# A change to a kernel

A Trainium2 kernel in Tile. Each change is traced through the code before it is run; then its result is given, and at the end why.

## The inputs

From the reference program:

~~~python
D_MODEL = 1024
BATCH = 1
SEQ = 1024
DEPTH = 2
RNN_WIDTH = 1024
RNN_BLOCKS = 16
RNN_CONV = 4
LRU_C = 8.0
NSA_HEADS = 16
NSA_KV_HEADS = 4
HEAD_DIM = 64
GQA_REP = NSA_HEADS // NSA_KV_HEADS
CMP_BLOCK = 32
CMP_STRIDE = 16
CMP_HIDDEN = 128
SLC_BLOCK = 64
SLC_TOPK = 4
WINDOW = 256
Q_CHUNK = 64
FORCE_BONUS = 1.0e4
ROPE_THETA = 500000.0
ROPE_DIM = HEAD_DIM // 4
SC_WIDTH = D_MODEL
SC_CONV = 3
D_FF = 2816
FFN_CONV = 3
EPS = 1e-6
NEG = -1e30
AB_SPLITS = (RNN_WIDTH, RNN_WIDTH, NSA_HEADS * HEAD_DIM) + (NSA_KV_HEADS * HEAD_DIM,) * 6 + (3 * NSA_HEADS,)
AB_IN = sum(AB_SPLITS)
AB_MIX = RNN_WIDTH + NSA_HEADS * HEAD_DIM
kernel_name = 'hybrid_rglru_nsa_shortconv_trunk'
~~~

The reference program's inputs, by name, type and shape:

~~~text
x: float32 [1, 1024, 1024]
c: float32 [1, 1024]
mod_w: float32 [2, 1024, 6144]
mod_b: float32 [2, 6144]
norm_mix_pre: float32 [2, 1024]
norm_mix_post: float32 [2, 1024]
norm_ffn_pre: float32 [2, 1024]
norm_ffn_post: float32 [2, 1024]
ab_w_in: float32 [1, 1024, 4656]
ab_conv_w: float32 [1, 4, 1024]
ab_conv_b: float32 [1, 1024]
lru_w_r: float32 [1, 16, 64, 64]
lru_b_r: float32 [1, 1024]
lru_w_i: float32 [1, 16, 64, 64]
lru_b_i: float32 [1, 1024]
lru_lam: float32 [1, 1024]
cmp_pe_k: float32 [1, 32, 64]
cmp_pe_v: float32 [1, 32, 64]
cmp_wk1: float32 [1, 2048, 128]
cmp_wk2: float32 [1, 128, 64]
cmp_wv1: float32 [1, 2048, 128]
cmp_wv2: float32 [1, 128, 64]
ab_w_out: float32 [1, 2048, 1024]
sc_w_in: float32 [1, 1024, 3072]
sc_conv_w: float32 [1, 3, 1024]
sc_conv_b: float32 [1, 1024]
sc_w_out: float32 [1, 1024, 1024]
ffn_w_gate: float32 [2, 1024, 2816]
ffn_w_up: float32 [2, 1024, 2816]
ffn_conv_w: float32 [2, 3, 2816]
ffn_conv_b: float32 [2, 2816]
ffn_w_down: float32 [2, 2816, 1024]
~~~

## The kernel

This version passes the check below. Parts that the changes do not touch are left out, as marked.

~~~python
import math
from contextlib import ExitStack
import itertools
import numpy as np
import concourse.bass as bass
import concourse.tile as tile
from concourse import mybir
from concourse._compat import with_exitstack
import concourse._compat as _compat
def _warn_once_fixed(msg, *args, **kwargs):
    kwargs.pop("level", None)
    pass
_compat.warn_once_per_call_stack = _warn_once_fixed
_compat.log.warn_once_per_call_stack = _warn_once_fixed
try:
    import concourse.bass as _b
    _b.log.warn_once_per_call_stack = _warn_once_fixed
except Exception:
    pass
FT = mybir.dt.float32
FR = mybir.dt.float32r
BF = mybir.dt.bfloat16
AF = mybir.ActivationFunctionType
OP = mybir.AluOpType
AX = mybir.AxisListType
PSUM = bass.MemoryType.PSUM
DRAM = bass.MemoryType.DRAM
T = 1024
D = 1024
NT = 8
NH = 16
NG = 4
HD = 64
FF = 2816
NF = FF // 128
NCMP = 64
NBLK = 16
NEG = -1e30
LRU_C = 8.0
EPS = 1e-6
def _col_layout():
    lay, off = {}, 0
    for name, n in (("c", 8), ("mod_b0", 48), ("mod_b1", 48),
                    ("mix_pre0", 8), ("mix_pre1", 8), ("mix_post0", 8), ("mix_post1", 8),
                    ("ffn_pre0", 8), ("ffn_pre1", 8), ("ffn_post0", 8), ("ffn_post1", 8),
                    ("ab_cw", 32), ("ab_cb", 8), ("b_r", 8), ("b_i", 8), ("lam", 8),
                    ("pe_k", 16), ("pe_v", 16), ("sc_cw", 24), ("sc_cb", 8),
                    ("ffn_cw0", 66), ("ffn_cw1", 66), ("ffn_cb0", 22), ("ffn_cb1", 22),
                    ("ident", 128), ("wk2", 128), ("wv2", 64),
                    ("tkc", 96), ("rst", 96), ("cmask", 512), ("win", 384)):
        lay[name] = (off, n)
        off += n
    return lay, off
COL, NCOL = _col_layout()
N_SMALL, N_MID = COL["wk2"][0], COL["win"][0]
def _unit_order():
    order = []
    def mod(i, *vs):
        return [("mod", i, v, k) for v in vs for k in range(8)]
    for k in range(8):
        order += [("modk", k, h) for h in range(2)]
        order += [("ab", j) for j, after in zip((24, 25, 36), (0, 1, 2)) if after == k]
    later = mod(0, 2, 4, 3)
    ab = [("ab", 28), ("ab", 29), ("k1", 0), ("k1", 1)]
    ab += [("ab", j) for j in (26, 27, 32)] + [("v1", 0), ("v1", 1)]
    ab += [("ab", j) for j in (33, 16, 17, 18, 19, 20, 21, 22, 23, 34, 35)]
    ab += [("ab", 0), ("ab", 8)]
    for j in range(7):
        ab += [("ab", j + 1), ("lru", j), ("ab", 9 + j)]
    ab += [("lru", 7), ("ab", 30), ("ab", 31)]
    for n, u in enumerate(ab):
        order.append(u)
        if u[0] == "ab" and later and n > 0:
            order.append(later.pop(0))
    order.extend(later)
    for g in range(4):
        order += [("abo", 2 * g), ("abo", 2 * g + 1), ("abo", 8 + 2 * g), ("abo", 9 + 2 * g)]
    def ffn(i, mods):
        for c in range(NF // 2 + 1):
            if c < NF // 2:
                for f in (2 * c, 2 * c + 1):
                    order.extend([("fg", i, f), ("fu", i, f)])
                    if mods and f > 1:
                        order.append(mods.pop(0))
            if c == NF // 2:
                order.extend(mods)
                order.extend(("fd", i, f) for f in range(NF - 4, NF))
            elif 0 < c < NF // 2 - 1:
                order.extend([("fd", i, 2 * c - 2), ("fd", i, 2 * c - 1)])
                if mods:
                    order.append(mods.pop(0))
    ffn(0, mod(0, 5) + mod(1, 1, 0))
    mods = mod(1, 2, 4, 3)
    for c in range(5):
        if c < 4:
            for j in (2 * c, 2 * c + 1):
                for k in (1, 2, 0):
                    order.append(("sc", 8 * k + j))
                    if mods:
                        order.append(mods.pop(0))
        if c in (1, 2):
            order.extend([("sco", 2 * c - 2), ("sco", 2 * c - 1)])
        if c == 4:
            order.extend(("sco", j) for j in range(4, 8))
    ffn(1, mod(1, 5))
    return order
UNITS = _unit_order()
GATES = ("ab", 36)
N_FIRST = 19
def _is_raw(u):
    return u[0] in ("mod", "modk", "lru")
def _is_mod(u):
    return u[0] == "mod"
class K:
    def __init__(self, ctx, tc, aps, stop_after=None, dbg=None):
        self.ctx, self.tc, self.nc = ctx, tc, tc.nc
        self.aps = aps
        self.stop_after = stop_after
        self.dbg = dbg or {}
    def pool(self, name, bufs=1, **kw):
        return self.tc.tile_pool(name=name, bufs=bufs, reuse_waits="tile", **kw)
    def col(self, name, j=0, n=1):
        o = COL[name][0] + j
        return self.colt[:, o:o + n]
    def pool_sub(self, out, a, b):
        self.nc.gpsimd.tensor_tensor(out, a, b, op=OP.subtract)
    def pool_add(self, out, a, b):
        self.nc.gpsimd.tensor_tensor(out, a, b, op=OP.add)
    def w_init(self, ns, nw):
        self.ns, self.nw = ns, nw
        self.w_next = 0
        self.w_st, self.w_hl = {}, {}
        self.w_dma_n, self.w_cap = 0, len(UNITS)
        self.w_done = set()
        self.w_split_n = 0
        self.w_used = set()
        self.mod_due = []
    def w_first(self, i):
        return i < N_FIRST and i % (self.n0 + self.ns) < self.n0
    def w_room(self):
        i = self.w_dma_n
        same = [k for k in range(i) if self.w_first(k) == self.w_first(i)]
        n = self.n0 if self.w_first(i) else self.ns
        return len(same) < n or same[-n] in self.w_done
    def w_pump(self, ahead):
        upto = min(len(UNITS), self.w_next + ahead)
        while True:
            moved = False
            while self.w_dma_n < min(len(UNITS), self.w_cap) and self.w_room():
                i = self.w_dma_n
                if self.w_first(i):
                    st = self.p_w0.tile([128, 1024], FT, name="w_st0", bufs=self.n0)
                else:
                    st = self.p_w.tile([128, 1024], FT, name="w_st", bufs=self.ns)
                n = 256 if UNITS[i][0] == "lru" else 1024
                self.nc.sync.dma_start(st[:, :n], self.aps["wu"][i][:, :n])
                self.w_st[i] = st
                self.w_dma_n += 1
                moved = True
            while self.w_split_n < upto and self.w_split_n < self.w_dma_n:
                i = self.w_split_n
                if _is_raw(UNITS[i]):
                    self.w_split_n += 1
                    moved = True
                    continue
                prev = [k for k in range(i) if not _is_raw(UNITS[k])]
                if len(prev) >= self.nw and prev[-self.nw] not in self.w_used:
                    break
                hi = self.p_w.tile([128, 1024], FR, name="w_hi", bufs=self.nw)
                lo = self.p_w.tile([128, 1024], FR, name="w_lo", bufs=self.nw)
                st = self.w_st.pop(i)
                if UNITS[i] == GATES:
                    h3, s3 = (x.rearrange("p (k n) -> p k n", n=128) for x in (hi, st))
                    self.nc.scalar.copy(h3[:, :, :64], s3[:, :, :64])
                    self.pool_sub(h3[:, :, 64:], s3[:, :, :64], h3[:, :, :64].bitcast(FT))
                    self.w_hl[i] = h3
                    self.w_done.add(i)
                    self.w_split_n += 1
                    moved = True
                    continue
                self.nc.scalar.copy(hi, st)
                for c in (slice(0, 512), slice(512, 1024)):
                    self.pool_sub(lo[:, c], st[:, c], hi[:, c].bitcast(FT))
                self.w_hl[i] = (hi.rearrange("p (k n) -> p k n", n=128), lo.rearrange("p (k n) -> p k n", n=128))
                self.w_done.add(i)
                self.w_split_n += 1
                moved = True
            if not moved:
                return
    def w_get(self, want, ahead=3):
        i = self.w_next
        assert UNITS[i] == want, (UNITS[i], want)
        self.w_pump(1)
        self.w_next += 1
        self.w_pump(ahead)
        if _is_raw(UNITS[i]):
            return i, self.w_st[i]
        assert i in self.w_hl, (i, want)
        return i, self.w_hl[i]
    def w_free(self, i, pump=0):
        if _is_raw(UNITS[i]):
            self.w_done.add(i)
            self.w_st.pop(i)
        else:
            self.w_hl.pop(i)
        self.w_used.add(i)
        if pump:
            self.w_pump(pump)
    def mod_unit(self, i, v, k):
        nc = self.nc
        ui, st = self.w_get(("mod", i, v, k))
        if k == 0:
            self.macc = self.new_macc(v)
            nc.vector.tensor_scalar(self.macc, st, self.cact[:, 0:1], None, op0=OP.mult)
        else:
            nc.vector.scalar_tensor_tensor(self.macc, st, self.cact[:, k:k + 1], self.macc, op0=OP.mult, op1=OP.add)
        self.w_free(ui)
        if k == 7:
            macc = self.macc
            def columns():
                m = self.psbig().rearrange("p a (b n) -> p (a b) n", n=128)
                for j in range(8):
                    nc.tensor.transpose(m[:, j, :], macc[:, j * 128:(j + 1) * 128], self.ident)
                mc = self.modc[:, i, v * 8:v * 8 + 8]
                nc.vector.tensor_reduce(mc, m, axis=AX.X, op=OP.add)
                nc.vector.tensor_tensor(mc, mc, self.col(f"mod_b{i}", v * 8, 8), op=OP.add)
            self.mod_due.append(columns)
    def mods_here(self, limit=99):
        n = 0
        while n < limit and self.w_next < len(UNITS) and _is_mod(UNITS[self.w_next]):
            self.mod_unit(*UNITS[self.w_next][1:])
            n += 1
            if n % 8 == 5 and self.mod_due:
                self.mod_due.pop()()
        if self.mod_due:
            self.mod_due.pop()()
    def mod_col(self, gain, i, v):
        c = self.p_sm.tile([128, 8], FT, name="rowc", bufs=2)
        self.nc.vector.scalar_tensor_tensor(c, self.modc[:, i, v * 8:v * 8 + 8], 1.0, self.col(gain, 0, 8), op0=OP.add, op1=OP.mult)
        return c
    def row(self, out, gain, i, v):
        nc = self.nc
        c = self.mod_col(gain, i, v)
        for h in range(2):
            ps = self.ps1()
            for k in range(4):
                nc.tensor.transpose(ps[:, k * 128:(k + 1) * 128], c[:, 4 * h + k:4 * h + k + 1].to_broadcast([128, 128]), self.ident)
            nc.scalar.copy(out[:, h * 512:(h + 1) * 512], ps)
    def rstd(self, x, junk):
        nc = self.nc
        v = self.p_sm.tile([128, 1], FT, name="rs_v", bufs=8)
        nc.scalar.activation(junk, x, AF.Square, accum_out=v)
        nc.vector.tensor_scalar(v, v, 1.0 / D, EPS, op0=OP.mult, op1=OP.add)
        r = self.p_sm.tile([128, 1], FT, name="rs_r", bufs=8)
        nc.gpsimd.tensor_tensor(r, v, self.mhalf, op=OP.pow)
        return r
    def bnd1(self, tt, rowG, src, dst, x, last=False):
        nc = self.nc
        s = slice(tt * 128, (tt + 1) * 128)
        nc.sync.dma_start(x, src[s, :])
        y = self.y[:, tt, :]
        r = self.rstd(y, self.junk())
        nc.vector.tensor_tensor(y, y, rowG, op=OP.mult)
        nc.vector.scalar_tensor_tensor(x, y, r, x, op0=OP.mult, op1=OP.add)
        nc.sync.dma_start(dst[s, :], x)
        if not last:
            r = self.rstd(x, self.junk())
            nc.scalar.activation(y, x, AF.Copy, scale=r)
    def to_h(self, src, half, A, B, tmp, ks=range(8)):
        nc = self.nc
        s = slice(half * 512, (half + 1) * 512)
        for k in ks:
            ps = self.ps1()
            for q in range(4):
                nc.tensor.transpose(ps[:, q * 128:(q + 1) * 128], src(4 * half + q)[:, k * 128:(k + 1) * 128], self.ident)
            hf = tmp()
            nc.vector.tensor_scalar(hf, ps, A[:, k:k + 1], B[:, k:k + 1], op0=OP.mult, op1=OP.add)
            nc.scalar.copy(self.hh[:, k, s], hf)
            if k % 2:
                self.pool_sub(self.hl[:, k, s], hf, self.hh[:, k, s].bitcast(FT))
            else:
                nc.vector.tensor_tensor(self.hl[:, k, s], hf, self.hh[:, k, s].bitcast(FT), op=OP.subtract)
    def proj(self, w, ps, m=128, halves=(0, 1)):
        hi, lo = w
        n = 0
        for k in range(8):
            for st, mv in ((hi, self.hh), (hi, self.hl), (lo, self.hh)):
                for h in halves:
                    self.nc.tensor.matmul(ps[:m, h, :], st[:, k, :m], mv[:, k, h * 512:(h + 1) * 512],
                                          start=(n == 0), stop=(n == 23))
                n += 1
    def down(self, tt, ws, acts, ps):
        n, last = 0, 3 * len(ws) - 1
        s = slice(tt * 128, (tt + 1) * 128)
        for (ah, al), (hi, lo) in zip(acts, ws):
            for st, mv in ((ah, hi), (ah, lo), (al, hi)):
                for h in range(2):
                    self.nc.tensor.matmul(ps[:, h, :], st[:, s], mv[:, 4 * h:4 * h + 4, :],
                                          start=(n == 0), stop=(n == last))
                n += 1
    def y_add(self, tt, ps):
        nc = self.nc
        y = self.y[:, tt, :]
        p = ps.rearrange("p a b -> p (a b)")
        if tt in self.y_has:
            nc.vector.tensor_tensor(y, p, y, op=OP.add)
        else:
            nc.scalar.copy(y, p)
            self.y_has.add(tt)
    def split(self, hi, lo, x, eng="pool", act=True):
        if act:
            self.nc.scalar.copy(hi, x)
        else:
            self.nc.vector.tensor_copy(hi, x)
        if eng == "pool":
            self.pool_sub(lo, x, hi.bitcast(FT))
        else:
            self.nc.vector.tensor_tensor(lo, x, hi.bitcast(FT), op=OP.subtract)
    def run(self):
        nc, tc, ctx, aps = self.nc, self.tc, self.ctx, self.aps
        self.p_c = ctx.enter_context(tc.tile_pool(name="const", bufs=1))
        self.p_sm = ctx.enter_context(tc.tile_pool(name="small", bufs=2))
        self.p_w = ctx.enter_context(tc.tile_pool(name="w", bufs=4))
        self.p_d = ctx.enter_context(tc.tile_pool(name="dram", bufs=1, space=DRAM))
        self.colt = self.p_c.tile([128, N_SMALL], FT, name="colt")
        nc.sync.dma_start(self.colt, aps["cols"][:, :N_SMALL])
        o = COL["ident"][0]
        self.ident = self.colt[:, o:o + 128]
        self.win = self.p_c.tile([128, 384], FT, name="win")
        o = COL["win"][0]
        nc.sync.dma_start(self.win, aps["cols"][:, o:o + 384])
        self.mhalf = self.p_c.tile([128, 1], FT, name="mhalf")
        nc.vector.memset(self.mhalf, -0.5)
        self.modc = self.p_c.tile([128, 2, 48], FT, name="modc")
        self.cact = self.p_c.tile([128, 8], FT, name="cact")
        nc.scalar.activation(self.cact, self.col("c", 0, 8), AF.Silu)
        self.w_init(3, 5)
        self.d_x = [self.p_d.tile([T, D], FT, name=f"d_x{i}") for i in range(3)]
        self.d_q = self.p_d.tile([NH, 2, HD, T], FT, name="d_q")
        self.d_k = self.p_d.tile([2, NG, 2, HD, T], FT, name="d_k")
        self.d_v = self.p_d.tile([2, NG, 128, NT * 2 * HD], FT, name="d_v")
        self.d_pg = self.p_d.tile([NG, NT, 128, 4, NCMP], FT, name="d_pg")
        self.d_rn = self.p_d.tile([8, 128, 2, T], FT, name="d_rn")
        es_h, es_kv = ExitStack(), ExitStack()
        self.mixer_ab_in(es_h, es_kv)
        es_h.close()
        p_y = ctx.enter_context(self.pool("y", side="right"))
        self.y = p_y.tile([128, NT, D], FT, name="y")
        with ExitStack() as es:
            self.attention(es)
        es_kv.close()
        with ExitStack() as es:
            self.rest(es)
        if self.dbg:
            for k, f in self.dbg.items():
                nc.sync.dma_start(aps[k], f(self))
    def mixer_ab_in(self, es, es_kv):
        nc, tc, aps = self.nc, self.tc, self.aps
        p_ps = es.enter_context(self.pool("psA", 4, space=PSUM))
        p_h = es.enter_context(self.pool("hA", side="right"))
        p_ac = es_kv.enter_context(self.pool("attc"))
        self.vcmp = p_ac.tile([128, NG, 2, HD], FR, name="vcmp")
        self.gates = p_ac.tile([128, NT, 48], FT, name="gates")
        self.sel = p_ac.tile([128, NG, NT, NBLK], FT, name="sel")
        self.psbig = lambda: p_ps.tile([128, 2, 512], FT, name="mm")
        self.ps1 = lambda: p_ps.tile([128, 2, 512], FT, name="mm")[:, 0, :]
        self.hh = p_h.tile([128, 8, T], FR, name="hh")
        self.hl = p_h.tile([128, 8, T], FR, name="hl")
        flat = lambda ps: ps.rearrange("p a b -> p (a b)")
        two = ("t1", "t2")
        mkbig = lambda p, two: lambda name, dt=FT: p.tile([128, 1024], dt, name=name, bufs=2 if name in two else 1)
        with self.pool("wkA0") as p:
            xs = []
            xt = p.tile([128, 8, T], FT, name="xt")
            self.new_macc = lambda v: self.p_sm.tile([128, D], FT, name="macc", bufs=1)
            self.p_w0, self.n0 = p, 4
            caps = (0,0,1,2,2,2,2,2)
            for tt in range(NT):
                xs.append(p.tile([128, D], FT, name="xs", bufs=5))
                nc.sync.dma_start(xs[tt], aps["x"][tt * 128:(tt + 1) * 128, :])
                self.w_cap = caps[tt]
                self.w_pump(0)
# ... lines 383 to 386 left out
            A = p.tile([128, 8], FT, name="A0")
# ... lines 388 to 390 left out
            def x_tile(tt):
                x = xs[tt]
                r = self.rstd(x, self.hl[:, tt, :])
                if tt < 5:
                    nc.gpsimd.tensor_scalar(x, x, r, 0.0, op0=OP.mult, op1=OP.add)
                else:
                    nc.vector.tensor_scalar(x, x, r, None, op0=OP.mult)
                psf = xps[tt % 3].rearrange("p a (b n) -> p (a b) n", n=128)
                for k in range(8):
                    nc.tensor.transpose(psf[:, k, :], x[:, k * 128:(k + 1) * 128], self.ident)
                nc.scalar.copy(xt[:, :, tt * 128:(tt + 1) * 128], psf)
            def mod_k(k, h, ui, w):
                st = w.rearrange("p (k n) -> p k n", n=256)
                if h == 0:
                    mas[k] = p.tile([128, 2, 2, 128], FT, name="ma", bufs=4)
# ... lines 406 to 414 left out
                if h == 0:
                    return
                mt = mps[:, k % 2].rearrange("p (a b) -> p a b", a=2)
                for v in range(2):
# ... lines 419 to 425 left out
            def h_k(k):
                sc, sh = A[:, k:k + 1], self.modc[:, 0, k:k + 1]
                hf = p.tile([128, D], FT, name="xs", bufs=5)
                nc.scalar.activation(self.hh[:, k, :], xt[:, k, :], AF.Identity, scale=sc, bias=sh)
                nc.scalar.activation(hf, xt[:, k, :], AF.Identity, scale=sc, bias=sh)
                for s in (slice(0, 512), slice(512, 1024)):
                    self.pool_sub(self.hl[:, k, s], hf[:, s], self.hh[:, k, s].bitcast(FT))
                ks.append(k)
                for want in opened:
                    part(want, k)
            def part(want, k):
                w, ps = opened[want][1:]
                if want == GATES:
                    parts = ((w, self.hh, 128), (w, self.hl, 64))[::1 if k < 7 else -1]
                else:
                    parts = ((w[0], self.hh, 128), (w[1], self.hh, 128), (w[0], self.hl, 128))
                for n, (st, mv, m) in enumerate(parts):
                    for h in range(2):
                        nc.tensor.matmul(ps[:m, h, :], st[:, k, :m], mv[:, k, h * 512:(h + 1) * 512],
                                         start=(k == 0 and n == 0), stop=(k == 7 and n == len(parts) - 1))
            def next_unit():
                u = UNITS[self.w_next]
                ui, w = self.w_get(u, 1)
                if u[0] == "modk":
                    mod_k(u[1], u[2], ui, w)
                else:
                    opened[u] = (ui, w, self.psbig())
                    for k in ks:
                        part(u, k)
# ... lines 455 to 464 left out
        sp8 = p_ac.tile([128, 2, 8], FT, name="sp8")
        spt = p_ac.tile([128, 6, 8], FT, name="spt")
# ... lines 467 to 485 left out
        colt2 = p.tile([128, N_MID - N_SMALL], FT, name="colt2")
        nc.sync.dma_start(colt2, aps["cols"][:, N_SMALL:N_MID])
        def col2(name):
            o, n = COL[name]
            return colt2[:, o - N_SMALL:o - N_SMALL + n]
        due = []
        seq = itertools.count()
        def later(n, f):
            due.append((self.tick + n, next(seq), f))
        def run_due():
            now = sorted(d for d in due if d[0] <= self.tick)
            for d in now:
                due.remove(d)
            for d in now:
                d[2]()
        self.tick = 0
        def unit(want, m=128):
            ui, w = self.w_get(want)
            ps = self.psbig()
            self.proj(w, ps, m)
            self.w_free(ui)
            return ps
        def step():
            self.tick += 1
            run_due()
            self.mods_here()
        KCW = T + 16
        es_r = ExitStack()
        kcp = es_r.enter_context(self.pool("kc"))
        bdk = [p.tile([128, NG, 128], FR, name=f"bdk{b}") for b in range(2)]
        vcmp = self.vcmp
        z = p.tile([128, 128], FT, name="z")
        nc.vector.memset(z, 0.0)
        for b in range(2):
            nc.vector.tensor_copy(bdk[b], z[:, None, :].to_broadcast([128, NG, 128]))
        w2 = {}
        for nm in ("wk2", "wv2"):
            n = COL[nm][1]
            hi, lo = p.tile([128, n], FR, name=nm + "h"), p.tile([128, n], FR, name=nm + "l")
# ... lines 525 to 527 left out
        def kc_unit(b, t):
            if t == 0:
                kcs[b] = []
                for e in range(2):
                    x = kcp.tile([128, NG, KCW], FR, name=f"kc{e}")
                    nc.vector.tensor_copy(x[:, :, T - 1:], z[:, None, :KCW - T + 1].to_broadcast([128, NG, KCW - T + 1]))
                    kcs[b].append(x)
            hi, lo = kcs[b]
# ... lines 536 to 548 left out
        def compress(b):
# ... lines 550 to 553 left out
            ba = p.tile([128, 128], FT, name="cba")
            nc.vector.memset(ba, 0.0)
            n = 0
            for lp in range(16):
                hi, lo = us[lp // 8][1]
                mv = [x[:, :, 2 * lp:2 * lp + 1009:16] for x in kc]
                for st, m in ((hi, mv[0]), (hi, mv[1]), (lo, mv[0])):
                    nc.tensor.matmul(hid.rearrange("p (g n) -> p g n", g=NG), st[:, lp % 8, :], m, start=(n == 0), stop=(n == 47))
                    n += 1
            pe = self.col("pe_k" if b == 0 else "pe_v", 0, 16)
# ... lines 564 to 569 left out
            bs = p.tile([128, 1], FT, name="cbias")
# ... lines 571 to 573 left out
            gh, gl_ = p.tile([128, 256], FR, name="cgh"), p.tile([128, 256], FR, name="cgl")
            self.split(gh, gl_, ge, "dve", act=False)
            def second():
                ps = self.psbig()
                if b == 0:
                    hi, lo = w2["wk2"]
                    o = ps[:, 0, :256]
                    for n, (st, m) in enumerate(((hi, gh), (hi, gl_), (lo, gh))):
                        nc.tensor.matmul(o, st, m, start=(n == 0), stop=(n == 2))
                    o = o.rearrange("p (g n) -> p g n", g=NG)
                    for s in range(2):
                        r = slice(64 * s, 64 * s + 64)
                        nc.scalar.copy(bdk[0][r, :, r], o[r])
                        nc.vector.tensor_tensor(bdk[1][r, :, r], o[r], bdk[0][r, :, r].bitcast(FT), op=OP.subtract)
                else:
                    hi, lo = w2["wv2"]
                    for g in range(NG):
                        sl = slice(g * 64, g * 64 + 64)
                        for n, (st, m) in enumerate(((gh, hi), (gh, lo), (gl_, hi))):
                            nc.tensor.matmul(ps[:64, 0, sl], st[:, sl], m, start=(n == 0), stop=(n == 2))
                    o = ps[:64, 0, :256].rearrange("p (g n) -> p g n", g=NG)
                    for r in (slice(0, 64), slice(64, 128)):
                        nc.scalar.copy(vcmp[r, :, 0], o)
                        nc.vector.tensor_tensor(vcmp[r, :, 1], o, vcmp[r, :, 0].bitcast(FT), op=OP.subtract)
            return second
        def k_unit(b, t):
            ps = unit(("ab", (28 if b == 0 else 32) + t))
            hi, lo = big("t1", FR), big("t2", FR)
            nc.scalar.copy(hi, flat(ps))
            nc.vector.tensor_tensor(lo, flat(ps), hi.bitcast(FT), op=OP.subtract)
            for e, x in enumerate((hi, lo)):
                for s in range(2):
                    nc.sync.dma_start(self.d_k[b, 2 * t + s, e], x[64 * s:64 * s + 64].bitcast(FT))
            step()
# ... lines 608 to 616 left out
        def gates_t():
            ps = self.psbig()
            for tt in range(NT):
                nc.tensor.transpose(ps[:, 0, tt * 64:(tt + 1) * 64], gl[:64, tt * 128:(tt + 1) * 128], self.ident[:64, :64])
            nc.scalar.copy(gates, ps[:, 0, :].rearrange("p (t c) -> p t c", c=64)[:, :, :48])
# ... lines 622 to 636 left out
        cs = rp.tile([128, 2, T], FT, name="cs")
        nc.sync.dma_start(cs, aps["rope"])
        def rope(rows, n):
            xs = []
            for x in range(2):
                a = rp.tile([128, T], FT, name=f"ra{x}")
                b = rp.tile([128, T], FT, name="ru")
# ... lines 644 to 648 left out
            for x in range(2):
                t = rp.tile([128, T], FT, name="rt")
                u = rp.tile([128, T], FT, name="ru")
# ... lines 652 to 654 left out
                hi = rp.tile([128, T], FR, name="rh")
                lo = rp.tile([128, T], FR, name="rl")
# ... lines 657 to 663 left out
        def q_cmp(j, qh, ql):
# ... lines 665 to 673 left out
            def trans():
# ... lines 675 to 683 left out
                mx = p.tile([128, 16], FT, name="cmx")
# ... lines 685 to 688 left out
                sr = p.tile([128, 16], FT, name="csr")
# ... lines 690 to 693 left out
                if j % 2 == 0:
                    imps[g] = p.tile([128, NT, NCMP + 4], FT, name="imp")
                    nc.gpsimd.memset(imps[g], 0.0)
                im = imps[g][:, :, 1:1 + NCMP]
                for s in range(2):
                    nc.vector.tensor_tensor(im, im, s4[:, :, s, :], op=OP.add)
                pg = big("t6")
                g4 = gates.rearrange("p t (h b) -> p t h b", b=3)[:, :, 2 * j:2 * j + 2, 0]
                nc.gpsimd.tensor_tensor(pg.rearrange("p (t s n) -> p t s n", t=NT, s=2), s4,
                                        g4[:, :, :, None].to_broadcast([128, NT, 2, NCMP]), op=OP.mult)
                dst = self.d_pg[g, :, :, 2 * (j % 2):2 * (j % 2) + 2, :].rearrange("t p s n -> p t (s n)")
# ... lines 705 to 708 left out
        def topk(g):
            im = imps[g]
            n = NT - 2
            s = p.tile([128, 5, n, NBLK], FT, name="tk")
            m8 = p.tile([128, n, 8], FT, name="tkm")
            c = p.tile([128, 2, n], FT, name="tkn")
# ... lines 715 to 742 left out
        def flush():
            while due:
                self.tick += 1
                run_due()
# ... lines 747 to 750 left out
            def v_t():
                ps = self.psbig()
                psf = ps.rearrange("p a (b n) -> p (a b) n", n=128)
                for tt in range(NT):
                    nc.tensor.transpose(psf[:, tt, :], vt[:, tt * 128:(tt + 1) * 128], self.ident)
                src = psf.rearrange("p t (g d) -> p g t d", g=2)
                for gg in range(2):
                    vx = mk_vx().rearrange("p (t e d) -> p t e d", t=NT, e=2)
                    nc.scalar.copy(vx[:, :, 0, :], src[:, gg])
                    nc.vector.tensor_tensor(vx[:, :, 1, :], src[:, gg], vx[:, :, 0, :].bitcast(FT), op=OP.subtract)
                    nc.sync.dma_start(self.d_v[b, 2 * t + gg], vx.rearrange("p t e d -> p (t e d)").bitcast(FT))
# ... lines 762 to 772 left out
        def conv(j):
            ps = unit(("ab", j))
            X = flat(ps)
            xc = big("t1")
            cw = lambda k: self.col("ab_cw", k * 8 + j)
            nc.scalar.activation(xc, X, AF.Identity, scale=cw(3), bias=self.col("ab_cb", j))
            for s in (1, 2, 3):
                nc.vector.scalar_tensor_tensor(xc[:, s:], X[:, :T - s], cw(3 - s), xc[:, s:], op0=OP.mult, op1=OP.add)
            xh, xl = big("t2", FR), big("t3", FR)
            self.split(xh, xl, xc)
            step()
            return xc, xh, xl
        def gate(j):
            ps = unit(("ab", 8 + j))
            gg = big("t4")
            nc.scalar.activation(gg, flat(ps), AF.Gelu_apprx_tanh)
            step()
            return gg
        def rnn(j, xc, xh, xl, gg):
            ui, bd = self.w_get(("lru", j))
            bh, bl = p.tile([128, 256], FR, name="bdh", bufs=1), p.tile([128, 256], FR, name="bdl", bufs=1)
# ... lines 794 to 813 left out
            nc.scalar.activation(w, w, AF.Sqrt)
            nc.gpsimd.tensor_tensor(i, i, xc, op=OP.mult)
            nc.vector.tensor_tensor(w, w, i, op=OP.mult)
            nc.vector.tensor_tensor_scan(th, a, w, 0.0, op0=OP.mult, op1=OP.add)
# ... lines 818 to 834 left out
    def att_first(self):
        p = self.p_kv
        self.KV = {}
        self.load_k(0)
        self.order = [(g, qt) for g in range(NG) for qt in ((0, 4, 1, 5, 2, 6, 3, 7) if g < NG - 1 else (0, 4, 5, 1, 6, 2, 7, 3))]
        self.first = self.unit_load(*self.order[0])
    def load_k(self, g):
        ks = []
        for b in range(2):
            t = self.p_kv.tile([128, 2, T], FT, name=f"k{b}", bufs=2 if b == 0 else 1)
            for s in range(2):
                self.nc.sync.dma_start(t[64 * s:64 * s + 64], self.d_k[b, g].rearrange("e d t -> d e t"))
            ks.append(t.bitcast(FR))
        self.KV[g] = [ks, None]
    def load_v(self, g):
        vs = []
        for b in range(2):
            t = self.p_kv.tile([128, NT, 2, HD], FT, name=f"v{b}", bufs=1)
            self.nc.sync.dma_start(t.rearrange("p t e d -> p (t e d)"), self.d_v[b, g])
            vs.append(t.bitcast(FR))
        self.KV[g][1] = vs
    def unit_load(self, g, qt):
        nc, p = self.nc, self.p_kv
        nk = 128 * (qt + 1)
        q = p.tile([128, 4, 128], FT, name="q", bufs=2)
        nc.sync.dma_start(q, self.d_q[4 * g:4 * g + 4, :, :, qt * 128:(qt + 1) * 128].rearrange("h e d t -> (e d) h t"))
        pg = p.tile([128, 4, NCMP], FT, name="pg", bufs=2)
        nc.sync.dma_start(pg, self.d_pg[g, qt])
        return {"g": g, "qt": qt, "q": q.bitcast(FR), "pg": pg, "nk": nk}
    def attention(self, es):
        nc, tc, aps = self.nc, self.tc, self.aps
        p_s = es.enter_context(self.pool("psS", 3, space=PSUM))
        p_t = es.enter_context(self.pool("psT", 3, space=PSUM))
# ... lines 868 to 871 left out
        self.junk = lambda: p2.tile([128, D], BF, name="junk")
        mk_pb = lambda: p2.tile([128, 1024], FT, name="pb", bufs=4)
        mk_ol = lambda: p2.tile([64, 4, 128], FT, name="ol", bufs=1)
        mk_of = lambda: p2.tile([128, 2, 128], FT, name="of", bufs=1)
        mk_oc = lambda: p2.tile([128, 2, 2, 128], FR, name="oc", bufs=2)
        for f in (mk_pb, self.junk, mk_ol, mk_of, mk_oc):
            f()
        p2.tile([128, 512], FT, name="dummy", bufs=1)
        self.ps1 = lambda: p_dn.tile([128, 512], FT, name="dn")
# ... lines 881 to 884 left out
        def y_half(tt, h, ps):
            y = self.y[:, tt, h * 512:(h + 1) * 512]
            if (tt, h) in self.y_has:
                nc.vector.tensor_tensor(y, ps, y, op=OP.add)
            else:
                nc.scalar.copy(y, ps)
                self.y_has.add((tt, h))
        def down_half(tt, h, ws, ah, al, s):
            ps = p_dn.tile([128, 512], FT, name="dn")
            n, last = 0, 3 * len(ws) - 1
            for f, (hi, lo) in enumerate(ws):
                for st, mv in ((ah, hi), (ah, lo), (al, hi)):
                    nc.tensor.matmul(ps, st[:, f, s], mv[:, 4 * h:4 * h + 4, :], start=(n == 0), stop=(n == last))
                    n += 1
            y_half(tt, h, ps)
        rn = {}
        def rn_load(c, tt):
            t = p.tile([128, 2, 2, 128], FT, name="rn", bufs=3)
            for f in range(2):
                nc.sync.dma_start(t[:, f], self.d_rn[2 * c + f, :, :, tt * 128:(tt + 1) * 128])
            rn[c, tt] = t.bitcast(FR)
        def filler(c, ws):
            tts = [qt for _, qt in self.order[8 * c:8 * c + 8]]
            rn_load(c, tts[0])
            for n, tt in enumerate(tts):
                if n < 7:
                    rn_load(c, tts[n + 1])
                t = rn.pop((c, tt))
                for h in range(2):
                    yield lambda h=h, t=t, tt=tt: down_half(tt, h, ws, t[:, :, 0, :], t[:, :, 1, :], slice(0, 128))
        def score_steps(st):
            g, qt, nk, q = (st[k] for k in ("g", "qt", "nk", "q"))
            bt = p.tile([128, T], FT, name="bt", bufs=1)
            nb = 2 * (qt + 1)
            nc.gpsimd.tensor_scalar(bt[:, :nk].rearrange("p (b k) -> p b k", k=64),
                                    self.sel[:, g, qt, :nb, None].to_broadcast([128, nb, 64]), 1.0, 0.0, op0=OP.mult, op1=OP.add)
            self.pool_add(bt[:, nk - 128:nk], bt[:, nk - 128:nk], win[:, 256:])
            ks = KV[g][0]
# ... lines 923 to 925 left out
            for hp in range(2):
                mx = p.tile([128, 2, 4], FT, name="mx", bufs=3)
                sm = p.tile([128, 2, 2], FT, name="sm", bufs=3)
                for hh in range(2):
                    h = 2 * hp + hh
                    P = mk_pb() if qt >= 4 else p.tile([128, 512], FT, name="ps", bufs=4)
                    W = p.tile([128, 384], FT, name="pw", bufs=8)
                    st["P"].append(P)
                    st["W"].append(W)
                    def scores(h=h, hh=hh, P=P, W=W, mx=mx, sm=sm):
                        prev = -3e38
                        for c0 in range(0, nk, 512):
                            n = min(512, nk - c0)
                            ps = p_s.tile([128, 512], FT, name="s")
# ... lines 940 to 945 left out
                        ps = p_s.tile([128, 512], FT, name="s")
# ... lines 947 to 957 left out
                def norm(hp=hp, sm=sm):
                    nc.vector.reciprocal(sm, sm)
                    nc.vector.tensor_tensor(sm, sm, gates[:, qt, 4 * g + 2 * hp:4 * g + 2 * hp + 2, 1:3], op=OP.mult)
                    for hh in range(2):
                        P, W = st["P"][2 * hp + hh], st["W"][2 * hp + hh]
                        nc.gpsimd.tensor_scalar(P[:, :nk], P[:, :nk], sm[:, hh, 0:1], 0.0, op0=OP.mult, op1=OP.add)
                        nc.gpsimd.tensor_scalar(W[:, :nw], W[:, :nw], sm[:, hh, 1:2], 0.0, op0=OP.mult, op1=OP.add)
                norm()
        def pv_steps(st):
            g, qt, nk, pg = (st[k] for k in ("g", "qt", "nk", "pg"))
            vs = KV[g][1]
            w0 = max(0, nk - 384)
            items = [("c", 0)] + [("s", k) for k in range(qt + 1)] + [("w", k) for k in range(w0 // 128, qt + 1)]
            tiles = {}
            O = p_o.tile([128, 4, 128], FT, name="o")
            last = len(items) - 1
            def tr(n):
                kind, k = items[n]
                ps = p_t.tile([128, 4, 128], FT, name="t")
# ... lines 977 to 985 left out
                hi = p2.tile([128, 4, 128], FR, name="pth", bufs=3)
# ... lines 987 to 990 left out
                else:
                    lo = p2.tile([128, 4, 128], FR, name="ptl", bufs=3)
                    nc.vector.tensor_tensor(lo, ps, hi.bitcast(FT), op=OP.subtract)
                    tiles[n] = (hi, lo)
            def pv(n):
                kind, k = items[n]
                hi, lo = tiles.pop(n)
                if kind == "c":
                    v = self.vcmp[:, g]
                else:
                    v = vs[0 if kind == "s" else 1][:, k]
                if lo is not None:
                    nc.tensor.matmul(O[:64], v[:, 0, :], lo, start=False, stop=False)
                nc.tensor.matmul(O, v, hi, start=(n == 0), stop=(n == last))
            tr(0)
            yield
            for n in range(len(items)):
                if n + 1 < len(items):
                    tr(n + 1)
                pv(n)
                yield
            ol = mk_ol()
            nc.scalar.copy(ol, O[64:])
            of = mk_of()
            oc = mk_oc()
            for s in range(2):
                nc.vector.tensor_tensor(of[64 * s:64 * s + 64], O[:64, s:4:2, :], ol[:, s:4:2, :], op=OP.add)
            nc.scalar.copy(oc[:, 0], of)
            nc.vector.tensor_tensor(oc[:, 1], of, oc[:, 0].bitcast(FT), op=OP.subtract)
            st["oc"] = oc
            yield
        units = self.order
        wsr, wsa = {}, {}
        fill = {}
        def group_w(g):
            a = [self.w_get(("abo", 2 * g + i), 1) for i in range(2)]
            b = [self.w_get(("abo", 8 + 2 * g + i), 1) for i in range(2)]
            wsr[g], wsa[g] = a, b
            fill[g] = filler(g, [x[1] for x in a])
        cur = self.first
        for _ in score_steps_run(score_steps(cur)):
            pass
        for n, (g, qt) in enumerate(units):
            if n % 8 == 0:
                if n:
                    for x in wsr[g - 1] + wsa[g - 1]:
                        self.w_free(x[0])
                group_w(g)
            nxt = None
            sc = iter(())
            if n + 1 < len(units):
                if units[n + 1][0] != g:
                    load_k(g + 1)
                nxt = unit_load(*units[n + 1])
                sc = score_steps(nxt)
                if units[n + 1][0] != g:
                    load_v(g + 1)
            pvs = pv_steps(cur)
            npv = len(range(cur["qt"] + 1)) + 2 + min(3, cur["qt"] + 1) + 1
            ns, nf = 5, 2
            done_s = done_f = 0
            k = 0
            for _ in pvs:
                k += 1
                while done_s < ns and done_s * npv <= k * ns:
                    f = next(sc, None)
                    if f:
                        f()
                    done_s += 1
                while done_f < nf and (done_f + 1) * npv <= (k + 1) * nf:
                    f = next(fill[g], None)
                    if f:
                        f()
                    done_f += 1
            for f in sc:
                f()
            ws = [x[1] for x in wsa[g]]
            oc = cur["oc"]
            for h in range(2):
                down_half(qt, h, ws, oc[:, 0], oc[:, 1], slice(0, 128))
            if g == NG - 1:
                if n % 8 == 0:
                    rowG = self.p_sm.tile([128, D], FT, name="macc", bufs=1)
                    self.row(rowG, "mix_post0", 0, 2)
                    bx = self.p_kv.tile([128, 2, T], FT, name="k0", bufs=2)
                self.bnd1(qt, rowG, aps["x"], self.d_x[0], bx[:, n % 2, :])
            cur = nxt
        for x in wsr[NG - 1] + wsa[NG - 1]:
            self.w_free(x[0])
    def rest(self, es):
        nc, tc, aps = self.nc, self.tc, self.aps
        p_ps = es.enter_context(self.pool("psF", 4, space=PSUM))
        p_h = es.enter_context(self.pool("hF"))
        p = es.enter_context(self.pool("wkF"))
        self.psbig = lambda: p_ps.tile([128, 2, 512], FT, name="mm")
        self.ps1 = lambda: p_ps.tile([128, 2, 512], FT, name="mm")[:, 0, :]
        self.hh = p_h.tile([128, 8, T], FR, name="hh")
        self.hl = p_h.tile([128, 8, T], FR, name="hl")
        flat = lambda ps: ps.rearrange("p a b -> p (a b)")
        big = lambda name, bufs=1, dt=FT: p.tile([128, 1024], dt, name=name, bufs=bufs)
        self.junk = lambda: p.tile([128, D], BF, name="junk")
        atile = lambda: (p.tile([128, 2, T], FR, name="ah", bufs=2), p.tile([128, 2, T], FR, name="al", bufs=2))
        def bnd2(i, gain, v_sc, v_sh, half, tmp, ks=range(8)):
            A, B = self.mod_col(gain, i, v_sc), self.modc[:, i, v_sh * 8:v_sh * 8 + 8]
            self.to_h(lambda tt: self.y[:, tt, :], half, A, B, tmp, ks)
        def chunk(kind, acts):
            us = [self.w_get(u) for u in kind]
            self.mods_here()
            for tt in range(NT):
                ps = self.psbig()
                self.down(tt, [u[1] for u in us], acts, ps)
                self.y_add(tt, ps)
            for u in us:
                self.w_free(u[0])
        pre = {}
        def pre_half(wants, half):
            for u in wants:
                self.mods_here()
                ui, w = self.w_get(u, 1)
                ps = self.psbig()
                self.proj(w, ps, halves=(half,))
                pre[u] = (ui, w, ps, 1 - half)
        def unit(want):
            if want in pre:
                ui, w, ps, half = pre.pop(want)
                self.proj(w, ps, halves=(half,))
            else:
                ui, w = self.w_get(want)
                ps = self.psbig()
                self.proj(w, ps)
            self.w_free(ui)
            return ps
        def last_chunk(kind, acts, i, gain, v, src, dst, nxt, wants=()):
            us = [self.w_get(u) for u in kind]
            rowG = self.p_sm.tile([128, D], FT, name="macc", bufs=1)
            self.row(rowG, gain, i, v)
            xs = [big("acc", 2), big("acc", 2), big("m", 2)]
            tm = big("m", 2)
            cnt = [0]
            def tmp():
                cnt[0] += 1
                return tm[:, 512 * (cnt[0] % 2):512 * (cnt[0] % 2) + 512]
            for tt in range(NT):
                ps = self.psbig()
                self.down(tt, [u[1] for u in us], acts, ps)
                self.y_add(tt, ps)
                self.bnd1(tt, rowG, src, dst, xs[tt % 3], nxt is None)
                if nxt and tt > 4:
                    bnd2(*nxt, 0, tmp, (range(0), range(0, 3), range(3, 8))[tt - 5])
            for u in us:
                self.w_free(u[0])
            if nxt:
                pre_half(wants, 0)
                bnd2(*nxt, 1, tmp)
        def gate_up(i, f):
            return unit(("fg", i, f)), unit(("fu", i, f))
        def gate_post(i, f, psg, psu, ah, al):
            X = flat(psg)
            acc = big("acc", 2)
            cw = lambda k: self.col(f"ffn_cw{i}", k * NF + f)
            nc.scalar.activation(acc, X, AF.Identity, scale=cw(2), bias=self.col(f"ffn_cb{i}", f))
            for s in (1, 2):
                nc.vector.scalar_tensor_tensor(acc[:, s:], X[:, :T - s], cw(2 - s), acc[:, s:], op0=OP.mult, op1=OP.add)
            nc.scalar.activation(acc, acc, AF.Silu)
            m = big("m", 2)
            nc.vector.tensor_tensor(m, acc, flat(psu), op=OP.mult)
            self.split(ah[:, f % 2], al[:, f % 2], m)
        def ffn(i, tail):
            self.y_has = set()
            acts = []
            for c in range(NF // 2):
                ah, al = atile()
                for e in range(2):
# ... lines 1164 to 1175 left out
        bnd2(0, "ffn_pre0", 4, 3, 0, tmp)
        ffn(0, (0, "ffn_post0", 5, self.d_x[0], self.d_x[1], (1, "mix_pre1", 1, 0), [("sc", 8), ("sc", 16)]))
        self.y_has = set()
        acts = []
# ... lines 1180 to 1204 left out
        self.mods_here()
        last_chunk([("sco", j) for j in range(4, 8)], acts, 1, "mix_post1", 2, self.d_x[1], self.d_x[2], (1, "ffn_pre1", 4, 3),
                   [("fg", 1, 0), ("fu", 1, 0)])
        ffn(1, (1, "ffn_post1", 5, self.d_x[2], aps["out"], None))
def score_steps_run(it):
    for f in it:
        f()
        yield
@with_exitstack
def trunk_kernel(ctx, tc, aps, stop_after=None, dbg=None):
    K(ctx, tc, aps, stop_after, dbg).run()
def _cols_of(v):
    v = np.asarray(v, np.float32)
    return v.reshape(-1, 128).T
def host_arrays(inp):
    f = lambda k: np.asarray(inp[k], np.float32)
    cols = np.zeros((128, NCOL), np.float32)
    def put(name, a):
        o, n = COL[name]
        cols[:, o:o + n] = a
# ... lines 1225 to 1272 left out
    for i, u in enumerate(UNITS):
# ... lines 1274 to 1289 left out
        else:
            wu[i] = ktile((fg if u[0] == "fg" else fu)[u[1]], u[2])
    return {"x": np.ascontiguousarray(f("x")[0]), "cols": cols, "rope": rope, "wu": wu}
def kernel(**inputs):
    import concourse.bacc as _bacc
    import concourse.tile as _tile
    from concourse.bass_utils import run_bass_kernel_spmd as _run
    nc = _bacc.Bacc("TRN2", target_bir_lowering=False, num_devices=1)
    arrays, aps = {}, {}
    for name, a in host_arrays(inputs).items():
        arrays[f"in_{name}_dram"] = a
        aps[name] = nc.dram_tensor(f"in_{name}_dram", a.shape, mybir.dt.from_np(a.dtype), kind="ExternalInput").ap()
    aps["out"] = nc.dram_tensor("out_0_dram", (T, D), FT, kind="ExternalOutput").ap()
    with _tile.TileContext(nc, schedule_with_timeline_sim=True) as tc:
        trunk_kernel(tc, aps)
    r = _run(nc, [arrays], core_ids=[0])
    return r.results[0]["out_0_dram"].reshape(1, T, D)
~~~

## The check

Each version is built for the chip and then run in the instruction-level simulator with its race detector on. The run must end, and the outputs must be finite and agree with the reference within bounds. A version can fail by a data race, a semaphore race, a deadlock, NaN or inf, wrong values, a read of memory that it has not written, or a refusal by the build. The simulator fills memory that was never written with NaN and refuses most reads of bytes that still belong to an earlier tile. Tile gives a tile its slot at its first write; tiles of one tag take their slots in the order in which the code first writes them, while other ready work may be reordered; a deadlock over slots is found when the kernel is built.

## Change 1, to the kernel above

~~~diff
--- before.py
+++ after.py
@@ -96,7 +96,7 @@
             for j in (2 * c, 2 * c + 1):
                 for k in (1, 2, 0):
                     order.append(("sc", 8 * k + j))
-                    if mods:
+                    if mods and j > 0:
                         order.append(mods.pop(0))
         if c in (1, 2):
             order.extend([("sco", 2 * c - 2), ("sco", 2 * c - 1)])
~~~

### Trace

1. The diff has one hunk, in `_unit_order`, inside the `for j in (2 * c, 2 * c + 1)` / `for k in (1, 2, 0)` loops. `if mods:` becomes `if mods and j > 0:`. It alters the contents of `UNITS`, which both the host weight array and every `w_get` follow. No tile, tag, PSUM bank, semaphore or shape is edited directly.

2. Count of the list. `mods = mod(1, 2, 4, 3)` yields 3 × 8 = 24 entries: v=2 k=0..7, then v=4 k=0..7, then v=3 k=0..7. The loop runs `c` = 0..3, two values of `j` each, three values of `k`, so 24 `sc` entries. Before the change each entry was followed by one pop, and all 24 were consumed exactly.

3. After the change, by hand:
   - First trip, c=0, j=0: sc 8, 16, 0 with no pop.
   - c=0, j=1: sc 9, 17, 1 with three pops, (1,2,0), (1,2,1), (1,2,2).
   - Middle, c=1: six pops, nine in all, ending at (1,4,0).
   - c=2: fifteen in all, ending at (1,4,6).
   - Last, c=3: twenty-one in all, ending at (1,3,4).

   Left in the list: (1,3,5), (1,3,6), (1,3,7).

4. Question: does anything append the leftovers? The earlier place has `order.extend(later)`, and `ffn` has `order.extend(mods)`. After the `sc` loop the code goes directly to `ffn(1, mod(1, 5))`, which builds its own list. `mods` is a local that is then dropped. Those three units are therefore absent from `UNITS`.

5. Question: does the consumer object at build time through `assert UNITS[i] == want`? `mods_here` runs while `_is_mod(UNITS[self.w_next])` and takes the arguments from the unit itself, so it accepts any number of mod units. `pre_half([("sc", 8), ("sc", 16)], 0)` calls `mods_here()` and then `w_get(u, 1)`; with sc 8 and sc 16 adjacent, the second call simply does nothing. Part of the short-convolution loop in `rest` is left out, so its calls are not inspected. Nothing printed demands a fixed count of mods.

6. Question: can the denser run of `sc` units exhaust the weight slots? A split goes ahead only past `if len(prev) >= self.nw and prev[-self.nw] not in self.w_used: break`, with nw=5. At sc 16 only sc 8 is held, since the four `fd` units were freed before `pre_half`. Fetches wait in `w_room` on `w_done`. Prefetch merely stops early, so no cycle over slots appears in the printed lines.

7. What the missing units were to do. In `mod_unit`, k=0 makes `macc` and k=1..4 accumulate into it. Only `if k == 7:` creates `columns` and appends it to `self.mod_due`. For (1,3) k=7 never comes, so `mc = self.modc[:, i, v * 8:v * 8 + 8]`, that is `modc[:, 1, 24:32]`, has no write.

8. Question: does another line write those columns? `modc` is allocated once in the `const` pool with `self.p_c.tile([128, 2, 48], FT, name="modc")`, and no printed memset covers it. The other printed writes through `columns` go to their own `v`: v=2 and v=4 at layer 1 are complete, and v=5, 1, 0 come from other lists. The left-out lines of `mod_k` serve the `modk` units of layer 0, whose printed use is `self.modc[:, 0, k:k + 1]`. Nothing printed fills layer 1, v=3.

9. Question: are the columns read? The `sco` tail calls `last_chunk(..., (1, "ffn_pre1", 4, 3), ...)`. `bnd2` then takes `A` from v=4, which is written, and `B = self.modc[:, i, v_sh * 8:v_sh * 8 + 8]` with i=1, v_sh=3: exactly columns 24:32. At tt=5 `range(0)` reads nothing. At tt=6, k=0..2, `nc.vector.tensor_scalar(hf, ps, A[:, k:k + 1], B[:, k:k + 1], ...)` reads column 24 first. The VectorE page of the Trainium skill says such a [P, 1] operand is read per partition, so all 128 values come from never-written SBUF.

10. Remaining place: `macc` with bufs=1. The half-accumulated v=3 tile has no later reader after its k=4 access; `rowG` in `last_chunk` takes the slot next. That release is ordinary, and `row` for `mix_post1` uses v=2, which is complete.

11. Weighing. The unwritten shift columns are read on every schedule, because no producer exists for them. Memory of a constant tile never written holds NaN, which would next spread through `hf`, `hh` and the second ffn to the output. The read itself is met first, so the forecast is a read of never-written memory, with a NaN report as the nearest alternative description. No build refusal or deadlock precedes it in the printed lines.

Verdict before the run: it reads memory that it has not written, or goes out of bounds (chance of passing: 2 in 100).

### Result

The version read memory that it had not written, or went out of bounds.

~~~text
RuntimeError: Attempt to read data for sbuf tensor modc_72 (id: 9) accessed memory that's uninitialized
~~~

## Trying a fix

Steps 3, 4, 7 and 9 hold: `modc_72` in the message is the `modc` tile whose layer 1, v=3 columns lose their k=7 unit. A repair must queue the three leftovers before `("sco", 4)`, where the printed `self.mods_here()` preceding `last_chunk` runs them before `bnd2` reads.

~~~diff
--- before.py
+++ after.py
@@ -102,4 +102,5 @@
             order.extend([("sco", 2 * c - 2), ("sco", 2 * c - 1)])
         if c == 4:
+            order.extend(mods)
             order.extend(("sco", j) for j in range(4, 8))
     ffn(1, mod(1, 5))
~~~

At c == 4 the list holds (1,3,5), (1,3,6), (1,3,7), so all 24 mod units return and `columns` writes `modc[:, 1, 24:32]` before `last_chunk`. The last run has four raw units instead of one; each frees its staging slot before the next is fetched by `w_get`, so three slots suffice. The risk is a left-out call in the short-convolution loop or a changed slot order under the scheduler. Both look small, and a pass is likely. Chance of passing: 90 in 100.

The patched version passed the check.

The run confirms that the three leftovers, queued before `("sco", 4)`, supply the missing columns; the patched version was not run on a chip. The patch cures the fault and keeps `j > 0`, giving up no part of the change. The forecast's "each frees its staging slot before the next is fetched by `w_get`" is false: `w_pump` fetches ahead while `w_room` allows, so with `ns` = 3 the next units may already be staged.

## Why change 1 failed

The rule comes from the message and the code: SBUF columns that no instruction has written may not be read by a VectorE instruction, a [P, 1] operand included. Before the change the loop's 24 `sc` entries matched the 24 entries of `mod(1, 2, 4, 3)`, so the list came out empty and needed no `order.extend(mods)` behind it.

A chip would be harmed too (not run): by the code the shift is never computed, so whatever those bytes hold would be added to the second feed-forward's input.

The trace in hindsight. Steps 3, 7 and 9 decided it, and they hold. Steps 5 and 6 lean on partly hidden code in `rest`, and step 10 assumes that `new_macc` is not rebound in left-out lines. The result settles step 5's doubt and step 6's for this version: no assertion and no slot cycle stopped the build. It agrees with step 8 that no hidden line fills those columns, and the patched version, which adds only the three units, passes. Step 11's order is borne out: the read was reported, not a NaN.

To carry over. When a change thins the condition under which a work list is drained into a schedule, count pops against entries and see whether a remainder is appended anywhere. Then follow each dropped entry to the result that it helps to make and to the first reader of that result; see too whether the entry that writes the result is among those dropped.
